# A change to a kernel

A Trainium2 kernel in Tile. Each change is traced through the code before it is run; then its result is given, and at the end why.

## The reference

~~~python
import math
import jax, jax.numpy as jnp
from jax import lax
import numpy as np
D_MODEL = 1024
BATCH = 1
SEQ = 1024
DEPTH = 1
MIX_WIDTH = D_MODEL
DIFF_WIDTH = MIX_WIDTH // 2
RET_WIDTH = MIX_WIDTH - DIFF_WIDTH
N_DIFF_HEADS = 4
DIFF_HEAD_DIM = DIFF_WIDTH // N_DIFF_HEADS // 2
DIFF_V_DIM = 2 * DIFF_HEAD_DIM
N_RET_HEADS = 4
RET_HEAD_DIM = RET_WIDTH // N_RET_HEADS
D_FF = 4 * D_MODEL
Q_BLOCK = 128
RET_CHUNK = 128
NORM_EPS = 1e-5
IN_WIDTH = 3 * DIFF_WIDTH + 4 * RET_WIDTH
kernel_name = "hybrid_diffattn_retention_block"
def rms_norm(x, g, eps=NORM_EPS):
    xf = x.astype(jnp.float32)
    y = xf * lax.rsqrt(jnp.mean(xf * xf, axis=-1, keepdims=True) + eps)
    return (y * g.astype(jnp.float32)).astype(x.dtype)
def alibi_slopes(n_heads):
    return jnp.exp2(-8.0 * jnp.arange(1, n_heads + 1, dtype=jnp.float32) / n_heads)
def diff_attention(q, k, v, lam):
    b, s = q.shape[0], q.shape[1]
    nb = s // Q_BLOCK
    scale = DIFF_HEAD_DIM ** -0.5
    slopes = alibi_slopes(N_DIFF_HEADS)
    kpos = jnp.arange(s, dtype=jnp.float32)
    qb = (q * scale).reshape(b, nb, Q_BLOCK, N_DIFF_HEADS, 2, DIFF_HEAD_DIM)
    qb = qb.transpose(1, 0, 3, 4, 2, 5)
    kt = k.transpose(0, 2, 3, 1, 4)
    vt = v.transpose(0, 2, 1, 3)
    def block(args):
        bi, qblk = args
        qpos = (bi * Q_BLOCK + jnp.arange(Q_BLOCK)).astype(jnp.float32)
        dist = qpos[:, None] - kpos[None, :]
        bias = jnp.where(dist >= 0, -slopes[:, None, None] * dist, -jnp.inf)
        scores = jnp.einsum('bhmqd,bhmkd->bhmqk', qblk, kt) + bias[None, :, None]
        p = jax.nn.softmax(scores, axis=-1)
        a = p[:, :, 0] - lam * p[:, :, 1]
        return jnp.einsum('bhqk,bhkv->bhqv', a, vt)
    out = lax.map(block, (jnp.arange(nb), qb))
    return out.transpose(1, 0, 3, 2, 4).reshape(b, s, N_DIFF_HEADS, DIFF_V_DIM)
def retention_chunkwise(q, k, v):
    b, s = q.shape[0], q.shape[1]
    C = RET_CHUNK
    nc = s // C
    log_g = jnp.log1p(-jnp.exp2(-5.0 - jnp.arange(N_RET_HEADS, dtype=jnp.float32)))
    i = jnp.arange(C, dtype=jnp.float32)
    rel = i[:, None] - i[None, :]
    d_intra = jnp.where(rel >= 0, jnp.exp(log_g[:, None, None] * jnp.maximum(rel, 0.0)), 0.0)
    q_decay = jnp.exp(log_g[:, None] * (i + 1.0))[None, :, :, None]
    k_decay = jnp.exp(log_g[:, None] * (C - 1.0 - i))[None, :, :, None]
    chunk_decay = jnp.exp(log_g * C)[None, :, None, None]
    k = k * (RET_HEAD_DIM ** -0.5)
    def to_chunks(t):
        return t.reshape(b, nc, C, N_RET_HEADS, t.shape[-1]).transpose(1, 0, 3, 2, 4)
    def step(state, inp):
        qc, kc, vc = inp
        intra = jnp.einsum('bhqd,bhkd->bhqk', qc, kc) * d_intra[None]
        o = (jnp.einsum('bhqk,bhkv->bhqv', intra, vc)
             + jnp.einsum('bhqd,bhdv->bhqv', qc, state) * q_decay)
        state = state * chunk_decay + jnp.einsum('bhkd,bhkv->bhdv', kc * k_decay, vc)
        return state, o
    state0 = jnp.zeros((b, N_RET_HEADS, RET_HEAD_DIM, RET_HEAD_DIM), jnp.float32)
    _, o = lax.scan(step, state0, (to_chunks(q), to_chunks(k), to_chunks(v)))
    return o.transpose(1, 0, 3, 2, 4).reshape(b, s, N_RET_HEADS, RET_HEAD_DIM)
def setup_inputs(seed: int = 0) -> dict:
    key = jax.random.key(seed)
    ks = jax.random.split(key, 16)
    f32 = jnp.float32
    def nrm(k, shape, scale):
        return jax.random.normal(k, shape, f32) * scale
    return {
        "x": nrm(ks[0], (BATCH, SEQ, D_MODEL), 1.0),
        "norm1_g": 1.0 + nrm(ks[1], (DEPTH, D_MODEL), 0.02),
        "w_in": nrm(ks[2], (DEPTH, D_MODEL, IN_WIDTH), D_MODEL ** -0.5),
        "lambda_q1": nrm(ks[3], (DEPTH, DIFF_HEAD_DIM), 0.1),
        "lambda_k1": nrm(ks[4], (DEPTH, DIFF_HEAD_DIM), 0.1),
        "lambda_q2": nrm(ks[5], (DEPTH, DIFF_HEAD_DIM), 0.1),
        "lambda_k2": nrm(ks[6], (DEPTH, DIFF_HEAD_DIM), 0.1),
        "diff_norm_g": 1.0 + nrm(ks[7], (DEPTH, DIFF_V_DIM), 0.02),
        "ret_norm_g": 1.0 + nrm(ks[8], (DEPTH, RET_WIDTH), 0.02),
        "w_out": nrm(ks[9], (DEPTH, MIX_WIDTH, D_MODEL), MIX_WIDTH ** -0.5),
        "norm2_g": 1.0 + nrm(ks[10], (DEPTH, D_MODEL), 0.02),
        "w_up": nrm(ks[11], (DEPTH, D_MODEL, D_FF), D_MODEL ** -0.5),
        "w_down": nrm(ks[12], (DEPTH, D_FF, D_MODEL), D_FF ** -0.5),
        "final_norm_g": 1.0 + nrm(ks[13], (D_MODEL,), 0.02),
    }
def reference(x, norm1_g, w_in, lambda_q1, lambda_k1, lambda_q2, lambda_k2,
              diff_norm_g, ret_norm_g, w_out, norm2_g, w_up, w_down, final_norm_g):
    b, s = x.shape[0], x.shape[1]
    f32 = jnp.float32
    splits = [DIFF_WIDTH, 2 * DIFF_WIDTH, 3 * DIFF_WIDTH,
              3 * DIFF_WIDTH + RET_WIDTH, 3 * DIFF_WIDTH + 2 * RET_WIDTH,
              3 * DIFF_WIDTH + 3 * RET_WIDTH]
    for l in range(DEPTH):
        lambda_init = 0.8 - 0.6 * math.exp(-0.3 * l)
        h = rms_norm(x, norm1_g[l])
        proj = jnp.einsum('bsd,de->bse', h, w_in[l]).astype(f32)
        dq, dk, dv, rq, rk, rv, rg = jnp.split(proj, splits, axis=-1)
        lam = (jnp.exp(jnp.sum(lambda_q1[l].astype(f32) * lambda_k1[l].astype(f32)))
               - jnp.exp(jnp.sum(lambda_q2[l].astype(f32) * lambda_k2[l].astype(f32)))
               + lambda_init)
        dq = dq.reshape(b, s, N_DIFF_HEADS, 2, DIFF_HEAD_DIM)
        dk = dk.reshape(b, s, N_DIFF_HEADS, 2, DIFF_HEAD_DIM)
        dv = dv.reshape(b, s, N_DIFF_HEADS, DIFF_V_DIM)
        a_out = diff_attention(dq, dk, dv, lam)
        a_out = rms_norm(a_out, diff_norm_g[l]) * (1.0 - lambda_init)
        a_out = a_out.reshape(b, s, DIFF_WIDTH)
        rq = rq.reshape(b, s, N_RET_HEADS, RET_HEAD_DIM)
        rk = rk.reshape(b, s, N_RET_HEADS, RET_HEAD_DIM)
        rv = rv.reshape(b, s, N_RET_HEADS, RET_HEAD_DIM)
        r_out = retention_chunkwise(rq, rk, rv)
        r_out = rms_norm(r_out, ret_norm_g[l].reshape(N_RET_HEADS, RET_HEAD_DIM))
        r_out = r_out.reshape(b, s, RET_WIDTH) * jax.nn.silu(rg)
        mix = jnp.concatenate([a_out, r_out], axis=-1).astype(x.dtype)
        x = x + jnp.einsum('bse,ed->bsd', mix, w_out[l])
        h2 = rms_norm(x, norm2_g[l])
        up = jnp.square(jax.nn.relu(jnp.einsum('bsd,df->bsf', h2, w_up[l])))
        x = x + jnp.einsum('bsf,fd->bsd', up, w_down[l])
    return rms_norm(x, final_norm_g)
_first_inputs = setup_inputs
def setup_inputs(seed=0):
    import zlib
    import numpy as np
    out = dict(_first_inputs(seed))
    spreads = {}
    factors = {'lambda_q1': 4.024,
     'lambda_k1': 2.917,
     'lambda_q2': 8.0,
     'diff_norm_g': 5.299,
     'ret_norm_g': 7.959,
     'norm2_g': 3.582,
     'final_norm_g': 2.733}
    for name, (base, spread) in spreads.items():
        noise = np.random.default_rng([zlib.crc32(name.encode()), seed]).standard_normal(out[name].shape)
        drawn = base * np.exp(spread * noise) if base else spread * noise
        out[name] = __import__('jax').numpy.asarray(drawn.astype(out[name].dtype))
    for name, factor in factors.items():
        out[name] = (out[name] * factor).astype(out[name].dtype)
    return out
_narrow_inputs = setup_inputs
def setup_inputs(seed=0):
    out = dict(_narrow_inputs(seed))
    wider = {'lambda_q2': 12.0, 'diff_norm_g': 3.99, 'ret_norm_g': 4.05, 'final_norm_g': 3.07}
    for name, times in wider.items():
        mean = out[name].mean()
        out[name] = (mean + times * (out[name] - mean)).astype(out[name].dtype)
    return out
_drawn_inputs = setup_inputs
def setup_inputs(seed=0):
    import zlib
    import numpy as np
    out = dict(_drawn_inputs(seed))
    spreads = {}
    factors = {'lambda_q2': 8.0}
    for name, (base, spread) in spreads.items():
        noise = np.random.default_rng([zlib.crc32(name.encode()), seed]).standard_normal(out[name].shape)
        drawn = base * np.exp(spread * noise) if base else spread * noise
        out[name] = __import__('jax').numpy.asarray(drawn.astype(out[name].dtype))
    for name, factor in factors.items():
        out[name] = (out[name] * factor).astype(out[name].dtype)
    return out
~~~

## The kernel

This version passes the check below. Parts that the changes do not touch are left out, as marked.

~~~python
import math
from contextlib import ExitStack
import numpy as np
import concourse.bass as bass
import concourse.tile as tile
from concourse import mybir
from concourse._compat import with_exitstack
F32 = mybir.dt.float32
F32R = mybir.dt.float32r
AF = mybir.ActivationFunctionType
ALU = mybir.AluOpType
P = 128
S = 1024
D = 1024
NB = S // P
KC = D // P
DFF = 4096
NFU = DFF // P
NH = 4
EPS = 1e-5
LAMBDA_INIT = 0.8 - 0.6 * math.exp(-0.3 * 0)
MASKED = -1.0e30
WARM = 10
SLOTS = {"x": 16, "raw": 5, "pair": 12, "m": 5, "p": 4, "tab": 2}
# ... lines 25 to 40 left out
):
    nc = tc.nc
    PSUM = bass.MemoryType.PSUM
    const = ctx.enter_context(tc.tile_pool(name="const", bufs=1))
    small = ctx.enter_context(tc.tile_pool(name="small", bufs=3))
    dram = ctx.enter_context(tc.tile_pool(name="dram", bufs=1, space=bass.MemoryType.DRAM))
    wst = ctx.enter_context(tc.tile_pool(name="wst", bufs=1))
    big = ctx.enter_context(tc.tile_pool(name="big", bufs=1))
    psU = ctx.enter_context(tc.tile_pool(name="psU", bufs=2, space=PSUM))
    psS = ctx.enter_context(tc.tile_pool(name="psS", bufs=2, space=PSUM))
    psT = ctx.enter_context(tc.tile_pool(name="psT", bufs=2, space=PSUM))
    def f(t):
        return t.bitcast(F32)
    def slot(tag, name, shape=(P, 1024), dt=F32):
        return big.tile(list(shape), dt, tag=tag, name=name, bufs=SLOTS[tag])
    def tiny(name, n=1):
        return small.tile([P, n], F32, name=name, tag=f"t{n}", bufs=12 if n < 4 else 6)
    def bank(name):
        return psU.tile([P, 512], F32, tag="u", name=name)
    def banks(name):
        return psS.tile([P, S], F32, tag="s", name=name)
    def tbank(name):
        return psT.tile([P, 512], F32, tag="t", name=name)
    def half(i):
        return slice(i * 512, i * 512 + 512)
    def blk(i):
        return slice(i * P, i * P + P)
    def split(hi, lo, src, lo_eng=None):
        nc.scalar.activation(hi, src, AF.Copy)
        (lo_eng or nc.vector).tensor_tensor(lo, src, f(hi), op=ALU.subtract)
    def weight_tiles(name, pool=None):
        raw = None
        if pool is None:
            raw = wst.tile([P, 1024], F32, tag="wraw", name=f"{name}_raw", bufs=2)
            hi = wst.tile([P, 1024], F32R, tag="whi", name=f"{name}_hi", bufs=2)
            lo = wst.tile([P, 1024], F32R, tag="wlo", name=f"{name}_lo", bufs=2)
        else:
            hi, lo = (slot(pool[i], f"{name}_{i}", dt=F32R) for i in range(2))
        return raw, hi, lo
    def weight(src, name, pool=None):
        raw, hi, lo = weight_tiles(name, pool)
        dst = raw if len(src.shape) == 2 else raw.rearrange("p (a b) -> p a b", a=src.shape[1])
        nc.sync.dma_start(dst, src)
        split(hi, lo, raw)
        return hi, lo
    def rsqrt_mean(dst, ssum, n, tmp):
        nc.vector.tensor_scalar(tmp, ssum, 1.0 / n, EPS, op0=ALU.mult, op1=ALU.add)
        nc.gpsimd.tensor_tensor(dst, tmp, nhalf[:, : dst.shape[-1]], op=ALU.pow)
    gains_sb = const.tile([P, 24], F32, name="gains_sb")
    nc.sync.dma_start(gains_sb, gains)
    g1 = gains_sb[:, 0:8]
    dng = const.tile([P, 1], F32, name="dng")
    nc.vector.tensor_scalar(dng, gains_sb[:, 8:9], 1.0 - LAMBDA_INIT, None, op0=ALU.mult)
    rng = gains_sb[:, 9:13]
    g2c = gains_sb[:, 13:21]
    ident = const.tile([P, P], F32, name="ident")
    maskM = const.tile([P, P], F32, name="maskM")
    ones = const.tile([P, P], F32, name="ones")
    nc.gpsimd.memset(ones, 1.0)
    nhalf = const.tile([P, NB], F32, name="nhalf")
    nc.gpsimd.memset(nhalf, -0.5)
    warm = tbank("warm")
    for i in range(WARM):
        nc.tensor.matmul(warm[:, blk(0)], ones, ones, start=True, stop=True)
    xg_hi = [slot("x", f"xg_hi{c}", dt=F32R) for c in range(KC)]
    xg_lo = [slot("x", f"xg_lo{c}", dt=F32R) for c in range(KC)]
    x_raw = [slot("pair", f"xTraw{c}") for c in range(KC)]
    w_units = {u: weight_tiles(f"w_in{u}") for u in (0, 4)}
    w_units[8] = (slot("raw", "w_in8_raw"),) + weight_tiles("w_in8", ("p", "p"))[1:]
    def load_x(c, lo_=0, n=S):
        cs = slice(lo_, lo_ + n)
        raw, hi, lo = x_raw[c][:, cs], xg_hi[c][:, cs], xg_lo[c][:, cs]
        nc.sync.dma_start(raw, xT[blk(c), cs])
        nc.scalar.activation(hi, raw, AF.Copy, scale=g1[:, c : c + 1])
        nc.vector.scalar_tensor_tensor(
            lo, raw, g1[:, c : c + 1], f(hi), op0=ALU.mult, op1=ALU.subtract
        )
    def load_w(u, i):
        ws_ = slice(i * 256, i * 256 + 256)
        raw, hi, lo = (t[:, ws_] for t in w_units[u])
        nc.sync.dma_start(raw, w_in[u, :, ws_])
        split(hi, lo, raw, nc.gpsimd)
    load_w(0, 0)
    load_x(0, 0, 512)
# ... lines 125 to 130 left out
        load_w(4, i)
        load_w(8, i)
        load_x(2 * i)
        load_x(2 * i + 1)
    w_units = {u: w_units[u][1:] for u in w_units}
    nc.sync.dma_start(ident, consts[:, 1152:1280])
    ss1 = const.tile([P, NB], F32, name="ss1")
    rstd1 = const.tile([P, NB], F32, name="rstd1")
    rstdB = slot("tab", "rstdB")
    for b in range(NB):
        xb = slot("pair", f"xb{b}")
        nc.sync.dma_start(xb, x[blk(b), :])
        nc.scalar.activation(xb, xb, AF.Square, accum_out=ss1[:, b : b + 1])
    for hf in range(2):
        ts = slice(hf * 4, hf * 4 + 4)
        rsqrt_mean(rstd1[:, ts], ss1[:, ts], D, tiny("ms", 4))
        diag = slot("pair", f"diag{hf}", (P, 4, P))
        for i in range(4):
            b = hf * 4 + i
            nc.vector.tensor_scalar(diag[:, i, :], ident, rstd1[:, b : b + 1], None, op0=ALU.mult)
        pb = tbank(f"rstdB_ps{hf}")
        nc.tensor.matmul(pb, ones, diag.rearrange("p a b -> p (a b)"), start=True, stop=True)
        nc.scalar.activation(rstdB[:, half(hf)], pb, AF.Copy)
    tabD = slot("tab", "tabD")
    nc.sync.dma_start(tabD, consts[:, 0:1024])
    nc.sync.dma_start(maskM, consts[:, 1024:1152])
    lv = slot("p", "lv", (P, 4, 64))
    nc.sync.dma_start(lv, lam_vecs.partition_broadcast(P))
    ld = const.tile([P, 2], F32, name="ld")
    lj = slot("p", "lj", (P, 64))
    for i in range(2):
        nc.vector.tensor_tensor_reduce(
            lj, lv[:, 2 * i, :], lv[:, 2 * i + 1, :], 1.0, 0.0, ALU.mult, ALU.add, ld[:, i : i + 1]
        )
    le = const.tile([P, 2], F32, name="le")
    nc.scalar.activation(le, ld, AF.Exp)
    neglam = const.tile([P, 1], F32, name="neglam")
    nc.vector.tensor_tensor(neglam, le[:, 1:2], le[:, 0:1], op=ALU.subtract)
    nc.vector.tensor_scalar(neglam, neglam, -LAMBDA_INIT, None, op0=ALU.add)
    def proj_matmuls(ps, w, hf, c):
        whi, wlo = w
        for a, r, first, last in (
            (whi, xg_hi, c == 0, False),
            (whi, xg_lo, False, False),
            (wlo, xg_hi, False, c == KC - 1),
        ):
            nc.tensor.matmul(ps, a[:, blk(c)], r[c][:, half(hf)], start=first, stop=last)
    def evacuate(dst, ps, tab, scale):
        if scale is None:
            nc.vector.tensor_tensor(dst, ps, tab, op=ALU.mult)
        else:
            nc.vector.scalar_tensor_tensor(dst, ps, scale, tab, op0=ALU.mult, op1=ALU.mult)
    def unit(u, dst, key, row=None, scale=None):
        w = weight(w_in[u], f"w_in{u}")
        t = slot("raw", f"proj{u}")
        tab = rstdB
        if row is not None:
            tab = t
            nc.sync.dma_start(t, decay[row : row + 1, :].partition_broadcast(P))
            nc.vector.tensor_tensor(t, t, rstdB, op=ALU.mult)
        for hf in range(2):
# ... lines 192 to 200 left out
    def q_scale(h):
        return 2.0 ** (8.0 * (h + 1) / NH) / 8.0
    raws = [dict() for _ in range(2 * NH)]
    def projections():
        for h in range(1, NH):
            yield from unit(h, raws[h], "q", scale=q_scale(h))
            yield from unit(4 + h, raws[h], "k")
            yield from unit(8 + h, raws[h], "v")
        for h in range(NH):
            d = raws[NH + h]
            yield from unit(16 + h, d, "k", row=4 + h)
            yield from unit(12 + h, d, "q", row=h)
            yield from unit(20 + h, d, "v")
            yield from unit(24 + h, d, "g")
    def pair(src, name):
        hi, lo = slot("pair", f"{name}_hi", dt=F32R), slot("pair", f"{name}_lo", dt=F32R)
        split(hi, lo, src)
        return hi, lo
    def to_tokens(src, hi_of, lo_of, name):
        for g in range(2):
            pt = tbank(f"{name}_tr{g}")
            for i in range(4):
                nc.tensor.transpose(pt[:, blk(i)], src[:, blk(g * 4 + i)], ident)
            p4 = pt.rearrange("p (a b) -> p a b", a=4)
            nc.scalar.activation(hi_of(g), p4, AF.Copy)
            nc.vector.tensor_tensor(lo_of(g), p4, f(hi_of(g)), op=ALU.subtract)
    def values(src, name):
        vs = [slot("pair", f"{name}_{g}", (P, 4, 2, P), F32R) for g in range(2)]
        to_tokens(src, lambda g: vs[g][:, :, 0, :], lambda g: vs[g][:, :, 1, :], name)
        return lambda j: vs[j // 4][:, j % 4, :, :].rearrange("p a b -> p (a b)")
    def attention(h, mix):
# ... lines 232 to 239 left out
        for hf in range(2):
# ... lines 241 to 254 left out
        ss = tiny("ass", NB)
        rstd = tiny("arstd", NB)
        def scores(t):
            L = (t + 1) * P
# ... lines 259 to 269 left out
            for m in range(2):
# ... lines 271 to 276 left out
                nc.scalar.activation(
                    sb[:, :L], sb[:, :L], AF.Exp, bias=mx[:, m : m + 1], scale=-1.0,
                    accum_out=sm[:, m : m + 1],
                )
                pm.append(sb)
            rs = tiny("rs", 2)
            nc.vector.reciprocal(rs, sm)
            cc = tiny("cc")
            nc.vector.tensor_scalar(
                cc, rs[:, 1:2], sm[:, 0:1], neglam, op0=ALU.mult, op1=ALU.mult
            )
            nc.vector.scalar_tensor_tensor(
                pm[0][:, :L], pm[1][:, :L], cc, pm[0][:, :L], op0=ALU.mult, op1=ALU.add
            )
            return pm[0], rs
        def to_keys(t, A):
            parts = []
            for g0 in range(0, t + 1, 4):
                n = min(4, t + 1 - g0)
                pt = tbank(f"at{h}_{t}_{g0}")
                for i in range(n):
                    nc.tensor.transpose(pt[:, blk(i)], A[:, blk(g0 + i)], ident)
                a2 = slot("pair", f"a{h}_{t}_{g0}", (P, 2, 512), F32R)
                ahi, alo = a2[:, 0, : n * P], a2[:, 1, : n * P]
                nc.scalar.activation(ahi, pt[:, : n * P], AF.Copy)
                nc.vector.tensor_tensor(alo, pt[:, : n * P], f(ahi), op=ALU.subtract)
                parts += [(ahi[:, blk(i)], alo[:, blk(i)]) for i in range(n)]
            return parts
        def weighted(t, parts, rs):
            po = tbank(f"av{h}_{t}")
            for j, (ahi, alo) in enumerate(parts):
                nc.tensor.matmul(po[:, :256], ahi, v(j), start=(j == 0), stop=False)
                nc.tensor.matmul(po[:, :256], alo, v(j), start=False, stop=(j == t))
            o1 = small.tile([P, P], F32, name="o1", tag="o", bufs=2)
            nc.scalar.activation(o1, po[:, P:256], AF.Copy, scale=rs[:, 0:1])
            nc.vector.scalar_tensor_tensor(
                o[:, t, :], po[:, 0:P], rs[:, 0:1], o1, op0=ALU.mult, op1=ALU.add
            )
            oj = small.tile([P, P], F32, name="oj", tag="oj", bufs=1)
            nc.scalar.activation(oj, o[:, t, :], AF.Square, accum_out=ss[:, t : t + 1])
        def finish(g):
            gs = slice(g * 4, g * 4 + 4)
            rsqrt_mean(rstd[:, gs], ss[:, gs], P, tiny("ams", 4))
            pt = tbank(f"amt{h}_{g}")
            for i in range(4):
                t = g * 4 + i
                nc.scalar.activation(o[:, t, :], o[:, t, :], AF.Copy, scale=rstd[:, t : t + 1])
                nc.tensor.transpose(pt[:, blk(i)], o[:, t, :], ident)
            nc.scalar.activation(mix[:, half(g)], pt, AF.Copy, scale=dng)
        yield 3
        ahead = scores(0)
        yield 2
        for n in range(len(late)):
            late.pop(0)()
        for t in range(NB):
            A, rs = ahead
            if t + 1 < NB:
                ahead = scores(t + 1)
            parts = to_keys(t, A)
            yield 1.4
            weighted(t, parts, rs)
            if t == 5:
                finish(0)
            yield 1.2
        late.append(lambda: finish(1))
    def retention(h, mix):
        d = raws[NH + h]
        kt = d.pop("k")
        khi, klo = pair(kt, f"k_r{h}")
        qt = d.pop("q")
        qs = [slot("pair", f"q_r{h}_{g}", (P, 4, 2, P), F32R) for g in range(2)]
        for g in range(2):
            q4 = qt[:, half(g)].rearrange("p (a b) -> p a b", a=4)
            split(qs[g][:, :, 0, :], qs[g][:, :, 1, :], q4)
        kd = [slot("pair", f"kd{h}_{i}", (P, NB, P), F32R) for i in range(2)]
        to_tokens(
            kt,
# ... lines 354 to 362 left out
        nc.scalar.activation(sg, gt, AF.Sigmoid)
        nc.vector.tensor_tensor(gt, gt, sg, op=ALU.mult)
        o = slot("m", f"ro{h}", (P, NB, P))
        ss = tiny("rss", NB)
        rstd = tiny("rrstd", NB)
        pst = banks(f"state{h}")
        def steps():
            st = None
            step = 0
            for g in range(2):
                ps = banks(f"rs{h}_{g}")
                for i in range(4):
                    c = g * 4 + i
                    q2 = qs[g][:, i, :, :].rearrange("p a b -> p (a b)")
                    o2 = i * 256
                    nc.tensor.matmul(
                        ps[:, o2 : o2 + 256], khi[:, blk(c)], q2, start=(i % 2 == 0), stop=False,
                        skip_group_check=True,
                    )
                    nc.tensor.matmul(
                        ps[:, o2 : o2 + P], klo[:, blk(c)], q2[:, :P], start=False, stop=True,
                        skip_group_check=True,
                    )
                p4 = ps.rearrange("p (a t b) -> p a t b", a=4, t=2)
                w = slot("tab", f"rw{h}_{g}", (P, 4, P))
                nc.scalar.activation(w, p4[:, :, 1, :], AF.Copy)
                nc.vector.tensor_tensor(w, p4[:, :, 0, :], w, op=ALU.add)
                nc.vector.tensor_tensor(
                    w, w, maskM.unsqueeze(1).to_broadcast([P, 4, P]), op=ALU.mult
                )
                a2 = slot("pair", f"ra{h}_{g}", (P, 2, 512), F32R)
                ahi, alo = a2[:, 0, :], a2[:, 1, :]
                split(ahi, alo, w.rearrange("p a b -> p (a b)"))
                yield step
                step += 1
                for i in range(4):
                    c = g * 4 + i
                    po = tbank(f"rp{h}_{c}")[:, :256]
                    if c:
                        for a in range(2):
                            nc.tensor.matmul(po, qs[g][:, i, a, :], st, start=(a == 0), stop=False)
                    nc.tensor.matmul(po, ahi[:, blk(i)], v(c), start=(c == 0), stop=False)
                    nc.tensor.matmul(po, alo[:, blk(i)], v(c), start=False, stop=True)
                    if c < NB - 1:
                        for a in range(2):
                            nc.tensor.matmul(
                                pst[:, :256], kd[a][:, c, :], v(c),
                                start=(c == 0 and a == 0), stop=(a == 1), skip_group_check=True,
                            )
                        s1 = small.tile([P, P], F32, name="s1", tag="s1", bufs=1)
                        nc.scalar.activation(s1, pst[:, P:256], AF.Copy)
                        nc.vector.tensor_tensor(s1, pst[:, :P], s1, op=ALU.add)
                        st = small.tile([P, 256], F32R, name="st", bufs=2, tag="st")
                        split(st[:, :P], st[:, P:], s1)
                    o1 = small.tile([P, P], F32, name="o1", tag="o", bufs=2)
                    nc.scalar.activation(o1, po[:, P:256], AF.Copy)
                    nc.vector.tensor_tensor(o[:, c, :], po[:, 0:P], o1, op=ALU.add)
                    oj = small.tile([P, P], F32, name="oj", tag="oj", bufs=1)
                    nc.scalar.activation(oj, o[:, c, :], AF.Square, accum_out=ss[:, c : c + 1])
                    yield step
                    step += 1
        def finish(g):
            gs = slice(g * 4, g * 4 + 4)
            rsqrt_mean(rstd[:, gs], ss[:, gs], P, tiny("rms", 4))
            pt2 = tbank(f"rmt{h}_{g}")
            for i in range(4):
                c = g * 4 + i
                nc.scalar.activation(o[:, c, :], o[:, c, :], AF.Copy, scale=rstd[:, c : c + 1])
                nc.tensor.transpose(pt2[:, blk(i)], o[:, c, :], ident)
            nc.vector.scalar_tensor_tensor(
                mix[:, half(g)], pt2, rng[:, h : h + 1], gt[:, half(g)], op0=ALU.mult, op1=ALU.mult
            )
        for step in steps():
            yield 3 if step in (0, 5) else 2.25
            if step == 0:
                for n in range(len(late)):
                    late.pop(0)()
            if step == 6:
                finish(0)
        if h < NH - 1:
            late.append(lambda: finish(1))
        else:
            finish(1)
    mixes = {}
    mix_parts = {}
    x1 = {}
    def out_pass(th, ch):
        two = banks(f"op{th}{ch}")
        ps = [two[:, half(0)], two[:, half(1)], bank(f"op{th}{ch}_2"), bank(f"op{th}{ch}_3")]
        for hd in range(2 * NH):
            if hd % 2 == 0:
                src = w_out[hd * P : hd * P + 256, half(ch)].rearrange("(i p) c -> p i c", p=P)
                whi, wlo = weight(src, f"w_out{th}{ch}{hd}")
            if ch == 0:
                m2 = slot("x", f"mx{hd}_{th}", (P, 2, 512), F32R)
                split(m2[:, 0, :], m2[:, 1, :], mixes[hd][:, half(th)])
                mix_parts[hd, th] = (m2[:, 0, :], m2[:, 1, :])
            mhi, mlo = mix_parts[hd, th]
            ws_ = half(hd % 2)
            for b in range(4):
                for m, r, first, last in (
                    (mhi, whi, hd == 0, False),
                    (mlo, whi, False, False),
                    (mhi, wlo, False, hd == 2 * NH - 1),
                ):
                    nc.tensor.matmul(ps[b], m[:, blk(b)], r[:, ws_], start=first, stop=last)
            yield
        for b in range(4):
            xb = x1[th * 4 + b][:, half(ch)]
            nc.vector.tensor_tensor(xb, ps[b], xb, op=ALU.add)
    ps0 = {}
    for hf in range(2):
        ps0[8, hf] = bank(f"pj8_{hf}")
    for u in (0, 4):
        t = banks(f"pj{u}")
        ps0[u, 0], ps0[u, 1] = t[:, half(0)], t[:, half(1)]
    for c in range(KC):
        for u in (0, 4, 8):
            for hf in range(2):
                proj_matmuls(ps0[u, hf], w_units[u], hf, c)
    for u, key, scale in ((0, "q", q_scale(0)), (4, "k", None), (8, "v", None)):
        t = slot("raw", f"proj{u}")
        for hf in range(2):
# ... lines 486 to 488 left out
    def fill(n=1):
        for _ in range(n):
            next(filler, None)
    def need(h, keys):
        while not all(k in raws[h] for k in keys):
            next(filler)
    late = []
    owed = 8
    def run(chain, rate=1):
        nonlocal owed
        for eighths in chain:
            owed += eighths * rate
            if owed >= 1:
                fill(int(owed))
                owed -= int(owed)
# ... lines 504 to 507 left out
    for h in range(NH):
        need(NH + h, "qkvg")
        mixes[NH + h] = slot("p", f"mix{NH + h}")
        if h == NH - 1:
# ... lines 512 to 514 left out
            run(retention(h, mixes[NH + h]), 0.25)
        else:
            run(retention(h, mixes[NH + h]))
    for b in range(NB):
        x1[b] = slot("raw" if b < 4 else "pair", f"x1_{b}")
        nc.sync.dma_start(x1[b], x[blk(b), :])
    fill(100)
    ss2 = const.tile([P, 2, NB], F32, name="ss2")
    r2 = const.tile([P, NB], F32, name="r2")
    x1_dram = [dram.tile([P, D], F32, name=f"x1d{b}", tag=f"x1d{b}", bufs=1) for b in range(NB)]
    hf32, hops = {}, {}
    def squares(th, ch):
        for b in range(th * 4, th * 4 + 4):
            junk = slot("tab", f"sq2_{b}_{ch}", (P, 512))
            nc.scalar.activation(
                junk, x1[b][:, half(ch)], AF.Square, accum_out=ss2[:, ch, b : b + 1]
            )
    def h_operand(name, src2, tag):
        hi = slot(tag, f"h{name}_hi", (P, 2, 512), F32R)
        lo = slot(tag, f"h{name}_lo", (P, 2, 512), F32R)
        split(hi, lo, src2)
        return hi, lo
    def second_norm(th):
        ts = slice(th * 4, th * 4 + 4)
        nc.vector.tensor_tensor(ss2[:, 0, ts], ss2[:, 0, ts], ss2[:, 1, ts], op=ALU.add)
        rsqrt_mean(r2[:, ts], ss2[:, 0, ts], D, tiny("n2", 4))
        xn = []
        for b in range(th * 4, th * 4 + 4):
            t = slot("pair" if th == 0 else "m" if b < 6 else "p", f"xn{b}")
            if th == 0 or b % 2:
                nc.vector.tensor_scalar(t, x1[b], r2[:, b : b + 1], None, op0=ALU.mult)
            else:
                nc.scalar.activation(t, x1[b], AF.Copy, scale=r2[:, b : b + 1])
            nc.sync.dma_start(x1_dram[b], x1[b])
            xn.append(t)
        yield
        for kk in range(2):
            for cp in range(2):
                tag = ("m" if kk == 0 else "p") if th else "tab" if kk and cp else "pair"
                t2 = slot(tag, f"hf{th}{kk}{cp}", (P, 2, 512))
                for i in range(2):
                    c = kk * 4 + cp * 2 + i
                    pt = tbank(f"hT{th}_{c}")
                    for j in range(4):
                        nc.tensor.transpose(pt[:, blk(j)], xn[j][:, blk(c)], ident)
                    nc.scalar.activation(t2[:, i, :], pt, AF.Copy, scale=g2c[:, c : c + 1])
                    if i == 0:
                        yield
                hf32[kk, th, cp] = t2
                if th == 0:
                    hops[f"B{kk + 1}1", cp] = h_operand(f"B{kk + 1}1_{cp}", t2, "x")
                yield
    def h_sum(key):
        for cp in range(2):
            b11, b21 = hf32[0, 0, cp], hf32[1, 0, cp]
            b12, b22 = hf32[0, 1, cp], hf32[1, 1, cp]
            dst, a, b, tag = {
                "T1": (b11, b12, b11, "pair"),
                "T2": (b11, b22, b11, "x"),
                "T3": (b12, b22, b12, "pair"),
                "T4": (b21, b21, b11, "pair"),
            }[key]
            nc.vector.tensor_tensor(dst, a, b, op=ALU.subtract)
            hops[key, cp] = h_operand(f"{key}_{cp}", dst, tag)
    NP = NFU // 2
    U_KEYS = ("A11", "S1", "S2", "S4", "S3", "A12", "A22")
    u_dram = {
        (k, g): dram.tile([P, 2, 512], F32, name=f"ud_{k}_{g}", tag=f"ud_{k}_{g}", bufs=1)
# ... lines 583 to 585 left out
    def w_ops(p):
        def factors(name, tags):
            return [
                slot(t, f"{name}{n}{p}", dt=F32R)
                if t in SLOTS
                else wst.tile([P, 1024], F32R, tag=t, name=f"{name}{n}{p}", bufs=2)
                for n, t in zip(("hi", "lo"), tags)
            ]
# ... lines 594 to 622 left out
        yield
    def up_product(ps, a, bname, first=True, chunks=range(4)):
        ahi, alo = a
        for c in chunks:
            bhi, blo = (t[:, c % 2, :] for t in hops[bname, c // 2])
            for l, r, f_, s_ in (
                (ahi, bhi, c == 0, False),
                (ahi, blo, False, False),
                (alo, bhi, False, c == 3),
            ):
                nc.tensor.matmul(
                    ps, l[:, blk(c)], r, start=first and f_, stop=s_, skip_group_check=True
                )
    up_state = {}
    def up_begin(p):
        gen = w_ops(p)
        return gen, next(gen)
    def up_head(p, begun=None):
        gen, ops = begun or up_begin(p)
        X = bank(f"upX{p}")
        YW = banks(f"upYW{p}")
        Y, W = YW[:, half(0)], YW[:, half(1)]
# ... lines 645 to 656 left out
        yield
    def up_middle(p, summed=False):
        gen, ops, X, W, sc, ca = up_state[p]
        if not summed:
# ... lines 661 to 671 left out
        yield
    def store(key, p, src):
        nc.sync.dma_start(u_dram[key, p // 2][:, p % 2, :], src)
    def relu2(t):
        nc.scalar.activation(t, t, AF.Relu)
        nc.scalar.activation(t, t, AF.Square)
    def up_tail(p):
        gen, ops, X, W, sc, ca = up_state.pop(p)
        Z = tbank(f"upZ{p}")
# ... lines 681 to 706 left out
        def load(k, n):
            t = slot("raw", f"dw{key}{g}{k}{n}", (P, 2, 512))
            nc.sync.dma_start(t, w_down[k, n, g].rearrange("p (a b) -> p a b", a=2))
            return t
# ... lines 711 to 734 left out
    def down_ops(akey, bkey, g):
        tag = ("whi", "wlo", "whi", "wlo", "wraw", "wraw")[n_down[0] % 6]
        n_down[0] += 1
        a = wst.tile([P, 2, 512], F32, tag=tag, name=f"da{akey}{g}", bufs=2)
        nc.sync.dma_start(a, u_dram[akey, g])
        ops = []
        for n, src in (("a", a), ("b", down_right(bkey, g))):
            hi = slot("x", f"d{n}hi{akey}{g}", (P, 2, 512), F32R)
            lo = slot("x", f"d{n}lo{akey}{g}", (P, 2, 512), F32R)
            split(hi, lo, src)
            ops += [hi, lo]
        return ops
    def down_matmuls(ps, ops, b, first, last):
        ahi, alo, bhi, blo = ops
        for j in range(2):
            for l, r, f_, s_ in (
                (ahi, bhi, j == 0, False),
                (ahi, blo, False, False),
                (alo, bhi, False, j == 1),
            ):
                nc.tensor.matmul(
                    ps, l[:, j, blk(b)], r[:, j, :],
                    start=first and f_, stop=last and s_, skip_group_check=True,
                )
    def add_to(b, hf, ps):
        xb = x1[b][:, half(hf)]
        nc.vector.tensor_tensor(xb, ps, xb, op=ALU.add)
    final = {}
    def half_square(b, hf):
        y = final[b][0] if b in final else slot("pair", f"y{b}")
        part = tiny("sf")
        nc.scalar.activation(y[:, half(hf)], x1[b][:, half(hf)], AF.Square, accum_out=part)
        return y, part
    def final_begin(b):
        y, part = half_square(b, 1)
        mean = tiny("mf")
        nc.vector.tensor_scalar(mean, part, 1.0 / D, EPS, op0=ALU.mult, op1=ALU.add)
        xb = x1[b][:, half(1)]
        nc.vector.tensor_tensor(xb, xb, gfB[:, half(1)], op=ALU.mult)
        final[b] = y, mean
    def final_end(b):
        y, part = half_square(b, 0)
        mean, rf = final.pop(b)[1], tiny("rf")
        nc.vector.tensor_scalar(mean, part, 1.0 / D, mean, op0=ALU.mult, op1=ALU.add)
        nc.gpsimd.tensor_tensor(rf, mean, nhalf[:, :1], op=ALU.pow)
        nc.scalar.activation(y[:, half(1)], x1[b][:, half(1)], AF.Copy, scale=rf)
        nc.sync.dma_start(out[blk(b), half(1)], y[:, half(1)])
        nc.vector.scalar_tensor_tensor(
            y[:, half(0)], x1[b][:, half(0)], rf, gfB[:, half(0)], op0=ALU.mult, op1=ALU.mult
        )
        nc.sync.dma_start(out[blk(b), half(0)], y[:, half(0)])
    for _ in out_pass(0, 1):
        pass
    squares(0, 0)
    squares(0, 1)
    filler = second_norm(0)
    for n, _ in enumerate(out_pass(1, 0)):
        if n not in (1, 2):
            fill()
    squares(1, 0)
    begun = [up_begin(0)]
    next(begun[0][0])
# ... lines 797 to 807 left out
    fill(100)
    first = [up_middle(p, True) for p in range(2)]
    for key in ("T1", "T2", "T3"):
        h_sum(key)
# ... lines 812 to 827 left out
    plan = (
        ("A11", "B11", "X", True, ((0, 0),)),
        ("S1", "T1", "Y", True, ((1, 1),)),
        ("S2", "T2", "X", False, ((0, 1),)),
        ("S4", "B22", "Y", False, ((0, 1),)),
        ("S3", "T3", "X", False, ((1, 0), (1, 1))),
        ("A12", "B21", "Y", True, ((0, 0),)),
        ("A22", "T4", "X", True, ((1, 0),)),
    )
    NG = NP // 2
    LAST = 4
    gfB = slot("tab", "gfB")
    nc.sync.dma_start(gfB, gf.partition_broadcast(P))
    ps = {}
    for i, (ak, bk, which, fresh, adds) in enumerate(plan):
        if fresh:
            if which == "X":
                t = [banks(f"dX{i}_{n}") for n in range(2)]
                ps[which] = [t[b // 2][:, half(b % 2)] for b in range(4)]
            else:
                ps[which] = [bank(f"dY{i}_0"), bank(f"dY{i}_1"), tbank(f"dY{i}_2"), tbank(f"dY{i}_3")]
        tail = i == len(plan) - 1
        kept = []
        for g in range(NG):
            ops = down_ops(ak, bk, g)
            if tail and g >= NG - LAST:
                kept.append((g, ops))
                continue
            for b in range(4):
                down_matmuls(ps[which][b], ops, b, fresh and g == 0, g == NG - 1)
            if i == 0 and g >= 2:
                for b in (g - 2,) if g < NG - 1 else range(g - 2, NB):
                    x1[b] = slot("m" if b < 5 else "p", f"x1r{b}")
                    nc.sync.dma_start(x1[b], x1_dram[b])
        for b in (0, 2, 1, 3):
            for g, ops in kept:
                down_matmuls(ps[which][b], ops, b, False, g == NG - 1)
            for th, hf in adds:
                add_to(th * 4 + b, hf, ps[which][b])
            if i == len(plan) - 3:
                final_begin(b)
            elif i == len(plan) - 2:
                final_end(b)
                final_begin(4 + b)
            elif tail:
                final_end(4 + b)
def _constants():
    i = np.arange(P)[:, None]
    c = np.arange(S)[None, :]
    dist = (c - (S - P) - i).astype(np.float64)
    tabD = np.where(dist <= 0, dist, MASKED)
    mask = (np.arange(P)[:, None] <= np.arange(P)[None, :]).astype(np.float64)
    consts = np.concatenate([tabD, mask, np.eye(P)], axis=1).astype(np.float32)
    log_g = np.log1p(-np.exp2(-5.0 - np.arange(NH, dtype=np.float64)))[:, None]
    pos = np.arange(S, dtype=np.float64)[None, :]
    decay = np.concatenate(
        [np.exp(log_g * pos), np.exp(-log_g * pos) * P**-0.5], axis=0
    ).astype(np.float32)
    return consts, decay
def _arrays(inputs):
    a = {k: np.asarray(v) for k, v in inputs.items()}
    x = a["x"][0]
    w_in = a["w_in"][0]
    nu = w_in.shape[1] // P
    def units(w):
        n = w.shape[1] // P
        return w.reshape(KC, P, n, P).transpose(2, 1, 0, 3).reshape(n, P, D)
    gains = np.zeros((P, 24), np.float32)
# ... lines 896 to 915 left out
def kernel(**inputs):
# ... lines 917 to 920 left out
    args = {
        k: nc.dram_tensor(f"in_{k}", v.shape, mybir.dt.from_np(v.dtype), kind="ExternalInput").ap()
        for k, v in arrays.items()
    }
    out = nc.dram_tensor("out_y", (S, D), F32, kind="ExternalOutput").ap()
# ... lines 926 to 930 left out
~~~

## The check

Each version is built for the chip and then run in the instruction-level simulator with its race detector on. The run must end, and the outputs must be finite and agree with the reference within bounds. A version can fail by a data race, a semaphore race, a deadlock, NaN or inf, wrong values, a read of memory that it has not written, or a refusal by the build. The simulator fills memory that was never written with NaN and refuses most reads of bytes that still belong to an earlier tile. Tile gives a tile its slot at its first write; tiles of one tag take their slots in the order in which the code first writes them, while other ready work may be reordered; a deadlock over slots is found when the kernel is built. The race detector takes semaphore waits and drains, with what follows from them, as order. Queue order serves between TensorE's matmuls and transposes, except in the row-tile case below; on another engine it does not order a compute instruction's write after an earlier compute instruction's read, whatever the distance. It also counts as data races, when nothing orders them, two engines on one PSUM bank and 32-partition quadrant, reads included; two matmuls from different row tiles of one tiling mode into one bank and quadrant; and two Pool instructions in which different Q7 cores both read or both write the same 16 partitions, the cores being counted from each operand's start partition. A wait on an engine's compute instruction covers its earlier compute instructions. Most reads of SBUF or PSUM bytes last written under another tensor's name are refused, padding included.

## Change 1, to the kernel above

~~~diff
--- before.py
+++ after.py
@@ -83,22 +83,24 @@
         nc.sync.dma_start(dst, src)
         split(hi, lo, raw)
         return hi, lo
-    def rsqrt_mean(dst, ssum, n, tmp):
-        nc.vector.tensor_scalar(tmp, ssum, 1.0 / n, EPS, op0=ALU.mult, op1=ALU.add)
-        nc.gpsimd.tensor_tensor(dst, tmp, nhalf[:, : dst.shape[-1]], op=ALU.pow)
+    def rsqrt(dst, ssum, eps):
+        nc.vector.tensor_scalar(dst, ssum, eps, -0.5, op0=ALU.add, op1=ALU.max)
+    def mean_square(junk, src, accum):
+        nc.scalar.activation(junk, src, AF.Square, scale=D**-0.5, accum_out=accum)
     gains_sb = const.tile([P, 24], F32, name="gains_sb")
     nc.sync.dma_start(gains_sb, gains)
     g1 = gains_sb[:, 0:8]
     dng = const.tile([P, 1], F32, name="dng")
-    nc.vector.tensor_scalar(dng, gains_sb[:, 8:9], 1.0 - LAMBDA_INIT, None, op0=ALU.mult)
-    rng = gains_sb[:, 9:13]
+    nc.vector.tensor_scalar(
+        dng, gains_sb[:, 8:9], (1.0 - LAMBDA_INIT) * P**0.5, None, op0=ALU.mult
+    )
+    rng = const.tile([P, 4], F32, name="rng")
+    nc.vector.tensor_scalar(rng, gains_sb[:, 9:13], P**0.5, None, op0=ALU.mult)
     g2c = gains_sb[:, 13:21]
     ident = const.tile([P, P], F32, name="ident")
     maskM = const.tile([P, P], F32, name="maskM")
     ones = const.tile([P, P], F32, name="ones")
     nc.gpsimd.memset(ones, 1.0)
-    nhalf = const.tile([P, NB], F32, name="nhalf")
-    nc.gpsimd.memset(nhalf, -0.5)
     warm = tbank("warm")
     for i in range(WARM):
         nc.tensor.matmul(warm[:, blk(0)], ones, ones, start=True, stop=True)
@@ -140,10 +142,10 @@
     for b in range(NB):
         xb = slot("pair", f"xb{b}")
         nc.sync.dma_start(xb, x[blk(b), :])
-        nc.scalar.activation(xb, xb, AF.Square, accum_out=ss1[:, b : b + 1])
+        mean_square(xb, xb, ss1[:, b : b + 1])
     for hf in range(2):
         ts = slice(hf * 4, hf * 4 + 4)
-        rsqrt_mean(rstd1[:, ts], ss1[:, ts], D, tiny("ms", 4))
+        rsqrt(rstd1[:, ts], ss1[:, ts], EPS)
         diag = slot("pair", f"diag{hf}", (P, 4, P))
         for i in range(4):
             b = hf * 4 + i
@@ -316,7 +318,7 @@
             nc.scalar.activation(oj, o[:, t, :], AF.Square, accum_out=ss[:, t : t + 1])
         def finish(g):
             gs = slice(g * 4, g * 4 + 4)
-            rsqrt_mean(rstd[:, gs], ss[:, gs], P, tiny("ams", 4))
+            rsqrt(rstd[:, gs], ss[:, gs], P * EPS)
             pt = tbank(f"amt{h}_{g}")
             for i in range(4):
                 t = g * 4 + i
@@ -423,7 +425,7 @@
                     step += 1
         def finish(g):
             gs = slice(g * 4, g * 4 + 4)
-            rsqrt_mean(rstd[:, gs], ss[:, gs], P, tiny("rms", 4))
+            rsqrt(rstd[:, gs], ss[:, gs], P * EPS)
             pt2 = tbank(f"rmt{h}_{g}")
             for i in range(4):
                 c = g * 4 + i
@@ -526,9 +528,7 @@
     def squares(th, ch):
         for b in range(th * 4, th * 4 + 4):
             junk = slot("tab", f"sq2_{b}_{ch}", (P, 512))
-            nc.scalar.activation(
-                junk, x1[b][:, half(ch)], AF.Square, accum_out=ss2[:, ch, b : b + 1]
-            )
+            mean_square(junk, x1[b][:, half(ch)], ss2[:, ch, b : b + 1])
     def h_operand(name, src2, tag):
         hi = slot(tag, f"h{name}_hi", (P, 2, 512), F32R)
         lo = slot(tag, f"h{name}_lo", (P, 2, 512), F32R)
@@ -537,7 +537,7 @@
     def second_norm(th):
         ts = slice(th * 4, th * 4 + 4)
         nc.vector.tensor_tensor(ss2[:, 0, ts], ss2[:, 0, ts], ss2[:, 1, ts], op=ALU.add)
-        rsqrt_mean(r2[:, ts], ss2[:, 0, ts], D, tiny("n2", 4))
+        rsqrt(r2[:, ts], ss2[:, 0, ts], EPS)
         xn = []
         for b in range(th * 4, th * 4 + 4):
             t = slot("pair" if th == 0 else "m" if b < 6 else "p", f"xn{b}")
@@ -759,29 +759,41 @@
     def add_to(b, hf, ps):
         xb = x1[b][:, half(hf)]
         nc.vector.tensor_tensor(xb, ps, xb, op=ALU.add)
+    def add_by_matmul(ps, src):
+        parts = slot("x", "addend", (P, 2, 512), F32R)
+        split(parts[:, 0, :], parts[:, 1, :], src)
+        one = slot("x", "one", (P, P), F32R)
+        nc.scalar.activation(one, ident, AF.Copy)
+        for i in range(2):
+            nc.tensor.matmul(ps, one, parts[:, i, :], start=False, stop=False, skip_group_check=True)
     final = {}
-    def half_square(b, hf):
+    def half_square(b, hf, src=None):
         y = final[b][0] if b in final else slot("pair", f"y{b}")
         part = tiny("sf")
-        nc.scalar.activation(y[:, half(hf)], x1[b][:, half(hf)], AF.Square, accum_out=part)
+        mean_square(y[:, half(hf)], x1[b][:, half(hf)] if src is None else src, part)
         return y, part
     def final_begin(b):
         y, part = half_square(b, 1)
         mean = tiny("mf")
-        nc.vector.tensor_scalar(mean, part, 1.0 / D, EPS, op0=ALU.mult, op1=ALU.add)
+        nc.vector.tensor_scalar(mean, part, EPS, None, op0=ALU.add)
         xb = x1[b][:, half(1)]
         nc.vector.tensor_tensor(xb, xb, gfB[:, half(1)], op=ALU.mult)
         final[b] = y, mean
-    def final_end(b):
-        y, part = half_square(b, 0)
+    def final_end(b, total=None):
+        y, part = half_square(b, 0, total)
         mean, rf = final.pop(b)[1], tiny("rf")
-        nc.vector.tensor_scalar(mean, part, 1.0 / D, mean, op0=ALU.mult, op1=ALU.add)
-        nc.gpsimd.tensor_tensor(rf, mean, nhalf[:, :1], op=ALU.pow)
+        left = x1[b][:, half(0)]
+        if total is not None:
+            nc.vector.tensor_tensor(left, total, gfB[:, half(0)], op=ALU.mult)
+        rsqrt(rf, part, mean)
         nc.scalar.activation(y[:, half(1)], x1[b][:, half(1)], AF.Copy, scale=rf)
-        nc.sync.dma_start(out[blk(b), half(1)], y[:, half(1)])
-        nc.vector.scalar_tensor_tensor(
-            y[:, half(0)], x1[b][:, half(0)], rf, gfB[:, half(0)], op0=ALU.mult, op1=ALU.mult
-        )
+        if total is None:
+            nc.vector.scalar_tensor_tensor(
+                y[:, half(0)], left, rf, gfB[:, half(0)], op0=ALU.mult, op1=ALU.mult
+            )
+        else:
+            nc.vector.tensor_scalar(y[:, half(0)], left, rf, None, op0=ALU.mult)
+        nc.scalar.dma_start(out[blk(b), half(1)], y[:, half(1)])
         nc.sync.dma_start(out[blk(b), half(0)], y[:, half(0)])
     for _ in out_pass(0, 1):
         pass
@@ -851,6 +863,8 @@
         for g in range(NG):
             ops = down_ops(ak, bk, g)
             if tail and g >= NG - LAST:
+                if not kept:
+                    add_by_matmul(ps[which][3], x1[NB - 1][:, half(0)])
                 kept.append((g, ops))
                 continue
             for b in range(4):
@@ -862,6 +876,9 @@
         for b in (0, 2, 1, 3):
             for g, ops in kept:
                 down_matmuls(ps[which][b], ops, b, False, g == NG - 1)
+            if tail and b == 3:
+                final_end(4 + b, ps[which][b])
+                continue
             for th, hf in adds:
                 add_to(th * 4 + b, hf, ps[which][b])
             if i == len(plan) - 3:
~~~

### Trace

1. The hunks in order.
 - `rsqrt_mean` becomes `rsqrt(dst, ssum, eps)`, one VectorE `tensor_scalar`. `mean_square` is a ScalarE Square with scale D**-0.5.
 - `dng` gains a factor P**0.5. `rng` becomes a `const` tile [P,4] with the same factor. `nhalf` goes.
 - The first-norm loop uses `mean_square` and `rsqrt` on `ss1`/`rstd1`, and tiny "ms" goes.
 - The attention and retention `finish` call `rsqrt` with P*EPS.
 - `squares` and `second_norm` use the new helpers on `ss2`/`r2`.
 - `add_by_matmul` adds two "x" tiles (`addend` [P,2,512], `one` [P,P]) and two matmuls into one PSUM bank.
 - `half_square` and `final_end` take an optional PSUM source, `final_begin` now only adds EPS, and one store moves to the ScalarE queue.
 - The tail calls `add_by_matmul` at the first kept g, and block 3 ends from PSUM.

2. Scaling. Square with scale 1/32 gives x*x/1024, and accumulated it is the mean. For the heads, 1/sqrt(ss/128 + EPS) = sqrt(128)/sqrt(ss + 128*EPS), which matches P*EPS and the P**0.5 factor on `dng` and `rng`. The algebra holds on condition that `rsqrt` really gives a power of -0.5.

3. Does it? The line is `nc.vector.tensor_scalar(dst, ssum, eps, -0.5, op0=ALU.add, op1=ALU.max)`. This computes max(ssum + eps, -0.5). The removed line used `op=ALU.pow` with a tile of -0.5. Here -0.5 is a lower bound on a sum of squares, which is never negative, so the bound does nothing: dst = ssum + eps. No later printed line raises it to a power. Each consumer (`diag`, `scale=rstd[...]`, `r2`, `rf`) multiplies by dst directly. The factor is therefore the mean square, or the sum of squares, in place of its inverse root.

4. Is the wrong factor finite everywhere, or does it overflow? By magnitude, stage by stage.
 - First norm: x is drawn with unit spread, so the mean square over 1024 is about 1.0 with deviation near 0.04. `rstd1` is close to 1 either way, and the projections stay near unit variance.
 - Retention: q and v are near unit, and k carries 128**-0.5, so each score is near unit. The output variance is about the sum of squared decays: near 16 for gamma = 1 - 1/32, and above 100 for gamma = 1 - 1/256 at late tokens. So o is about 4 to 11, and ss over 128 columns about 2e3 to 1.6e4.
 - `finish`: o times ss is about 8e3 to 1.8e5, times sqrt(128) = 11.3, times a gain near 8 and a silu gate of a few tenths. `mix` comes to about 3e5 up to several 1e6, where the correct value is of order 1 to 10.
 - `out_pass`: w_out has scale 1024**-0.5, so x1 lands around 1e6.

5. Second norm: `ss2` is the mean square of x1, about 1e12, finite. `r2` is about 1e12, and `xn` about 1e18. With `g2c` near 3.6 the operand is a few 1e18, still below 3.4e38.
 - The up product keeps this scale. `relu2` applies Relu and then Square: (several 1e18)^2 is 1e37 or more for a typical element. Over 1024 x 4096 elements, those several deviations out pass 3.4e38 and become inf.
 - The residual could at best come back near 1e36 if no such element existed.

6. Would the output still be finite if the Square in `relu2` happened to stay in range? `half_square` squares x1/32. Anything above about 6e20 overflows fp32, while x1 would be near 1e36. `part` is then inf, `mean` is inf, and `rsqrt(rf, part, mean)` gives max(inf, -0.5) = inf. y is multiplied by `rf`, so the stored output is inf or NaN. For the final square to survive, x1 after mixing would have to be near 1e3, three orders below the estimate. An inf reaching a split also makes NaN through src - hi.

7. Attention depends on lines left out (`attention`, `scores`) and on lambda. Its own head factor can only add magnitude to the residual; the retention half alone carries steps 4 to 6.

8. Are the new operands legal? `rsqrt(rf, part, mean)` passes `mean` as a [P,1] fp32 scalar and -0.5 as an immediate, which the Trainium skill allows on VectorE, SBUF to SBUF. `rng` is written from `gains_sb` before `finish` reads it. `nhalf` is gone from every printed use; left-out regions cannot be checked.

9. `add_by_matmul`: does "x" with 16 slots lock up? NG = 8 and LAST = 4, so kept starts at g = 4. The order of first writes is four tiles for g4, then `addend` and `one`, then twelve for g5 to g7: 18 in all. The last two need two slots to come free, such as those of `addend` and `one`. Their readers are the subtraction in `addend`'s own split and the two matmuls written before any kept matmul, which need x1[7]'s left half (last added at i == 4), `ident` and the earlier matmuls into ps[3], and nothing of g5 to g7, so those slots come free. No cycle.

10. Accumulation: X is fresh at the tail, and g == 0 issued `start=True` into ps[3]. By g = 4 the written bits are set, so `start=False` adds x1 through an identity split in hi and lo. That is correct. `down_matmuls` then completes the sum.

11. PSUM reading at the end: ScalarE squares `total` and VectorE multiplies it by `gfB`. Both read one bank, and unordered reads would collide. Tile tracks same-bank pairs of two engines within a tensor and serializes them, and both follow the last matmul by data dependence. The write to `left` follows the `addend` split's reads of x1[7], a tracked write-after-read. The two stores take different halves of `out`.

12. Weighing: the schedule, slots and banks close. The fault is the operator in `rsqrt`, certain on every schedule. It would first look like plain wrong values, but the growth of steps 4 to 6 goes beyond fp32, so inf or NaN is expected in the up Square or, at the latest, in the final squares and the output. Finite wrong values is the second possibility.

Verdict before the run: it produces NaN or inf (chance of passing: 1 in 100).

### Result

The version produced NaN or inf.

~~~text
NonfiniteError: dt.float32@ca0_5436_set:[[1024, 128], [1, 1024]]_acted has 55727 nonfinite elements, 42.516326904296875%
~~~

## Trying a fix

Step 3 found it: op1=ALU.max makes `rsqrt` return ssum + eps. The message's tile is [128, 1024]; 55727 of its 131072 elements, 42.516%, are nonfinite after an activation. That likely is step 5's Square in `relu2`, Relu having zeroed about half.

~~~diff
--- before.py
+++ after.py
@@ -85,5 +85,5 @@
         return hi, lo
     def rsqrt(dst, ssum, eps):
-        nc.vector.tensor_scalar(dst, ssum, eps, -0.5, op0=ALU.add, op1=ALU.max)
+        nc.vector.tensor_scalar(dst, ssum, eps, -0.5, op0=ALU.add, op1=ALU.pow)
     def mean_square(junk, src, accum):
         nc.scalar.activation(junk, src, AF.Square, scale=D**-0.5, accum_out=accum)
~~~

With ALU.pow each call gives (ssum + eps)**-0.5, which the scales D**-0.5 and P**0.5 expect. All five calls go through this line, and every base is positive. Tiles and order do not change, and the build already passed. The remaining risks are VectorE's acceptance of pow, and a race or wrong sum in `add_by_matmul` or the PSUM ending that the overflow hid. Both look closed, so a pass is likely. Chance of passing: 92 in 100.

The patched version was refused by the build.

~~~text
DOES NOT COMPILE: (TensorScalarPtr: I-223)Source Kernel "kernel:"File "kernel.py",line 87 [INTERNAL_ERROR] [NCC_IXCG864] ISA check failed
 6# 0x000055A03252459B in bin/walrus_driver
[cut]
~~~

### A second try, on top of the first

The first try's patch fell short: the NaN question was never reached. The ISA check refuses I-223, a TensorScalarPtr at kernel.py line 87, which is the `tensor_scalar` in `rsqrt`. The same line built with `op1=ALU.max`, with the same operands and the same immediate, so what is refused is `ALU.pow` in this VectorE instruction. The kernel before the change raised to the power on Pool, by `nc.gpsimd.tensor_tensor` with `nhalf` holding -0.5, and passed. A repair has to take the power there again. VectorE adds eps, or the pointer scalar `mean`, into `ssum` itself: no printed line reads those columns of `ss1`, `ss`, `ss2` or `part` after `rsqrt`, so no scratch tile is needed. `nhalf` returns; the D and P scalings stay.

~~~diff
--- before.py
+++ after.py
@@ -85,5 +85,6 @@
         return hi, lo
     def rsqrt(dst, ssum, eps):
-        nc.vector.tensor_scalar(dst, ssum, eps, -0.5, op0=ALU.add, op1=ALU.pow)
+        nc.vector.tensor_scalar(ssum, ssum, eps, None, op0=ALU.add)
+        nc.gpsimd.tensor_tensor(dst, ssum, nhalf[:, : dst.shape[-1]], op=ALU.pow)
     def mean_square(junk, src, accum):
         nc.scalar.activation(junk, src, AF.Square, scale=D**-0.5, accum_out=accum)
@@ -102,4 +103,6 @@
     ones = const.tile([P, P], F32, name="ones")
     nc.gpsimd.memset(ones, 1.0)
+    nhalf = const.tile([P, NB], F32, name="nhalf")
+    nc.gpsimd.memset(nhalf, -0.5)
     warm = tbank("warm")
     for i in range(WARM):
~~~

The Pool power is the form that the passing kernel built, and all operands start at partition 0, so each Q7 core keeps its own partitions. The only tile added is `nhalf`, 32 bytes per partition, less than the tiles of tag t4 that the change freed. Tile orders the write into `ssum` after its activation and before Pool's read. What stays untested is `add_by_matmul` and the ending from PSUM, where the overflow could have hidden a fault. Chance of passing: 91 in 100.

The patched version passed the check.

The pass confirms that the power on Pool builds and closes the overflow, and it shows no further fault in `add_by_matmul` or the PSUM ending; the patched version was not run on a chip. The patch cures the fault. It gives up the one-instruction form of `rsqrt`, and Pool and `nhalf` return. That the change freed all tiles of tag t4 is a guess at left-out lines. The second try says that a repair "has to" take the power on Pool, which is too strict: the Trainium skill names a VectorE reciprocal followed by a ScalarE square root as another way to an inverse root. That form was not run here.

## Why change 1 failed

The deciding rule is the code's own arithmetic: a maximum is not a power. Before the change, `op=ALU.pow` on Pool with `nhalf` gave the inverse root. The first try met a second rule, shown by the build's refusal: `ALU.pow` in this VectorE `tensor_scalar` fails the ISA check. A chip would be harmed too by the maximum, because the printed instruction computes the wrong factor on any machine.

The trace in hindsight. The forecast was right. Step 3 decided it, and steps 4 to 6 carried it to overflow.

Step 5 is likely false in "those several deviations out pass 3.4e38": 42.5% of the reported region is nonfinite, so if it is the `relu2` output, most positive elements overflowed. That puts typical inputs above 1.8e19, not at "a few 1e18".

The slot numbers of step 9 recount correctly: 4 + 2 + 12 = 18 tiles on "x", NG = 8, kept from g = 4.

Step 7 left attention's size to unprinted lines and lambda. Steps 9 to 11 named no second fault; the patched version keeps the added matmuls and both final stores, and it passed, so their conclusions hold in the simulator. Step 8 passed the operands of `rsqrt`, which held for the add and the maximum; the first try showed that this does not carry over to a power in the same instruction.

To carry over. When a normalisation helper is rewritten, read the ALU op itself and evaluate it on a positive sum, then follow the factor's magnitude through later products and squares to tell wrong finite values from overflow. When putting the right op back, use an engine and an instruction in which it is known to build, or check that the new form builds.
